# A change to a kernel

A Trainium2 kernel in raw Bass. Each change is traced through the code before it is run; then its result is given, and at the end why.

## The inputs

From the reference program:

~~~python
D_MODEL = 1024
BATCH = 1
SEQ = 512
DEPTH = 2
HEAD_DIM = 64
N_HEADS_A = 8
N_HEADS_B = 8
N_KV_HEADS_B = 2
DILATED_BRANCHES = ((128, 1), (512, 4), (2048, 16))
WINDOW_B = 128
REL_BUCKETS = 32
REL_MAX_DIST = 1024
N_REL_HEADS = N_HEADS_A + N_HEADS_B
D_ATTN_IN = (3 * N_HEADS_A + N_HEADS_B + 2 * N_KV_HEADS_B) * HEAD_DIM
D_ATTN_OUT = (N_HEADS_A + N_HEADS_B) * HEAD_DIM
RWKV_HEAD = 64
RWKV_HEADS = D_MODEL // RWKV_HEAD
DECAY_LORA = 64
AAA_LORA = 64
GATE_LORA = 128
D_FF = 4 * D_MODEL
N_ATTN_LAYERS = (DEPTH + 1) // 2
N_RWKV_LAYERS = DEPTH // 2
NORM_EPS = 1e-6
GN_EPS = 64e-5
NEG_INF = -1e30
F32 = jnp.float32
DEPTH_2 = 1
PLE_DIM = 256
S5_WIDTH = 512
S5_GROUP = 16
S5_GROUPS = S5_WIDTH // S5_GROUP
S5_STATE = 64
S5_DT_MIN = 1e-3
S5_DT_MAX = 1e-1
LRU_WIDTH = 1280
LRU_HEADS = 10
LRU_HEAD_DIM = LRU_WIDTH // LRU_HEADS
LRU_C = 8.0
CONV_WIDTH = 4
IN_COLS = 2 * S5_WIDTH + 2 * LRU_WIDTH + 2 * D_MODEL
_drawn_inputs = setup_inputs
def setup_inputs(seed=0):
    out = dict(first_inputs(seed))
    for name, value in second_inputs(seed + 1).items():
        if name != "x":
            out[name + "_2"] = value
    return out
def setup_inputs(seed=0):
    import zlib
    import numpy as np
    out = dict(_drawn_inputs(seed))
    spreads = {}
    factors = {'attn_sink': 8.0,
     'rk_gn_b': 4.613,
     'rk_w1': 5.709,
     'rk_w2': 6.013,
     's5_a_re_2': 64.0,
     's5_a_im_2': 37.576,
     's5_log_dt_2': 45.056,
     's5_b_re_2': 52.864,
     's5_b_im_2': 54.632,
     's5_c_re_2': 52.768,
     's5_c_im_2': 51.952,
     'conv_b_2': 5.697,
     'lru_b_a_2': 44.761,
     'lru_b_x_2': 8.0,
     'g_post_2': 2.849}
    for name, (base, spread) in spreads.items():
        noise = np.random.default_rng([zlib.crc32(name.encode()), seed]).standard_normal(out[name].shape)
        drawn = base * np.exp(spread * noise) if base else spread * noise
        out[name] = __import__('jax').numpy.asarray(drawn.astype(out[name].dtype))
    for name, factor in factors.items():
        out[name] = (out[name] * factor).astype(out[name].dtype)
    return out
~~~

## The kernel

This version passes the check below. Parts that the changes do not touch are left out, as marked.

~~~python
from contextlib import ExitStack
import numpy as np
import concourse.bass as bass
from concourse import mybir
P = 128
SEQ = 512
D = 1024
DT = D // P
FF = 4 * D
FT = FF // P
HEAD = 64
NORM_EPS = 1e-6
# ... lines 13 to 15 left out
UPB = 8
RING = 4
AHEAD = 2
BLOCK = UPB * P
CH = 64
NCH = SEQ // CH
LEVELS = 6
S5W, S5G, S5N = 512, 32, 64
ST = S5G * S5N // P
XT = S5W // P
LRUW = 1280
LT = LRUW // P
CONV = 4
# ... lines 29 to 52 left out
def plan():
    first_block, first_tile, last_tile, split_count = {}, {}, [], []
    tile = split = 0
    for name, n, k in DENSE:
        first_block[name], first_tile[name] = len(last_tile), tile
        units = n * k
        for b in range(-(-units // UPB)):
            last = min(units, (b + 1) * UPB) - 1
# ... lines 61 to 66 left out
SHAPE = {name: (n, k) for name, n, k in DENSE}
# ... lines 68 to 79 left out
for _name, _n in [("norm_g", 8 * DT), ("mu_prev", 6 * DT), ("mu_next", 6 * DT), ("k_k", DT), ("k_a", DT),
# ... lines 81 to 83 left out
                  ("sink", 16)]:
    COLS[_name] = _at
    _at += _n
# ... lines 87 to 95 stand in the diff
def constants():
    c = np.zeros((P, NCONST), np.float32)
    def put(name, a):
        c[:, CONSTS[name]:CONSTS[name] + a.shape[1]] = a
    heads = np.kron(np.eye(P // HEAD), np.ones((HEAD, HEAD)))
    put("mean", np.full((P, P), 1.0 / D))
# ... lines 102 to 107 stand in the diff
    def both(m):
        return np.concatenate([m, m], axis=0)
    def level(rows_first, l):
        w = 1 << l
        same = (row // (2 * w)) == (col // (2 * w))
        low, high = (row, col) if rows_first else (col, row)
        return same & (low // w % 2 == 0) & (high // w % 2 == 1)
    put("eye", both(np.eye(CH)))
# ... lines 116 to 122 stand in the diff
    d = np.arange(2 * SEQ) - (SEQ - 1)
    n = np.abs(d)
    nf = np.maximum(n, 1).astype(np.float32)
# ... lines 126 to 135 left out
def program(nc, t, out):
    ctx = ExitStack()
    with ctx:
# ... lines 139 to 141 left out
        def sem(name):
            if name not in sems:
                sems[name] = ctx.enter_context(nc.semaphore(name))
            return sems[name]
        def rounded(name, buf, width, first=0, dtype=F32R):
# ... lines 147 to 176 left out
        def bank(b, width=SEQ):
            return ps[:, b * SEQ:b * SEQ + width]
# ... lines 179 to 186 left out
        def const(name, i=0, width=P):
            return consts[:, CONSTS[name] + i * width:CONSTS[name] + (i + 1) * width]
        def square_tile(n, x):
            return u_tile(x) if n % 2 else sq[:, x % 2 * SEQ:(x % 2 + 1) * SEQ]
        def of_head(a, e):
            return a[e * HEAD:(e + 1) * HEAD, :]
        def chunks(a):
            return a.rearrange("p (c s) -> p c s", c=NCH)
        def mask(name, i):
            return const(name, i, CH).unsqueeze(1).to_broadcast([P, NCH, CH])
# ... lines 197 to 199 left out
        def derived(at, n=1):
# ... lines 201 to 247 left out
        FEATURES, SCORES = ["al", "ro", "ka", "be", "kd", "g"], ["L", "Ma", "Mb", "Mr", "T", "TT", "LM"]
        feats = [[{name: spare.pop(0) for name in FEATURES} for _ in range(2)] for _ in range(2)]
        R = [{name: spare.pop(0) for name in SCORES} for _ in range(2)]
# ... lines 251 to 256 left out
        v_alone = [sq[:, e * SEQ:(e + 1) * SEQ] for e in range(2)]
        v_st = R[1]["TT"]
        w_alone, u_alone, *s_alone = [[[alone_b[d][e][:, k * CH:(k + 1) * CH] for e in range(2)] for d in range(2)]
                                      for k in range(4)]
        p_end = [[take(NCH) for _ in range(2)] for _ in range(2)]
# ... lines 262 to 270 left out
        def unit(u_, m, c):
            n, d = u_
            return n(2 * m, d * m + c)
        def by_scores(u_, c):
            n, d = u_
            return n(15, 8 * d + c)
# ... lines 277 to 393 left out
        def _(pe):
# ... lines 395 to 437 left out
                    nc.tensor.matmul(bank(7), const("mean"), square_tile(n, x),
                                     start=x == 0, stop=x == DT - 1).then_inc(sem("sq_used"), 1)
# ... lines 440 to 528 left out
                nc.tensor.matmul(bank(6 + x % 2), const("head_sum"), sq[:, x % 2 * SEQ:(x % 2 + 1) * SEQ],
                                 start=True, stop=True).then_inc(sem("kk_summed"), 1)
# ... lines 531 to 540 left out
            def each(out, a, alone):
                pe.nop(nofuse=True)
                for c in range(NCH):
                    for e in range(2):
# ... lines 545 to 556 stand in the diff
                for at in range(0, SEQ, P):
                    mm = nc.tensor.transpose(out[:, at:at + P], a[:, at:at + P], const("ident"))
                return mm
            def level_product(out, a, pad, l, h):
                pe.nop(nofuse=True)
                of = pad.rearrange("p (e m b h w) -> p e m b h w", e=2, m=NCH, h=2, w=1 << l)
                for m in range(NCH):
                    rows, block = slice(m % 2 * CH, (m % 2 + 1) * CH), slice(m // 2 * P, (m // 2 + 1) * P)
                    to = out[rows, block].rearrange("p (e b h w) -> p e b h w", e=2, h=2, w=1 << l)
                    mm = nc.tensor.matmul(to[:, :, :, h, :], a[:, m * CH:(m + 1) * CH], of[:, :, m, :, h, :],
                                          start=True, stop=True)
                return mm
            A, B, C, O = [[bank(4 * d + x) for d in range(2)] for x in range(4)]
            def hidden_out(f, step):
                n, d = f
                pe.wait_ge(sem("lora2_landed"), n(16, 16))
# ... lines 573 to 589 stand in the diff
            def slot(k, F, s, S, o, Q, f, o_freed):
                d = k[1] if k else 1 - s[1]
                r, q = R[d], 1 - d
                def chunk(j):
                    c = j if q == 0 else NCH - 1 - j
                    return slice(c * CH, (c + 1) * CH)
                def scan_w(j):
# ... lines 597 to 599 left out
                    if j == 0:
                        pe.wait_ge(sem("masked_v"), unit(s, 3, 3))
                        pe.wait_ge(sem("turned"), unit(s, 2, 2))
                        pe.wait_ge(sem("v_turned"), s[0](1, 1))
                    else:
                        pe.wait_ge(sem("state_ready"), unit(s, 7, j))
                    pe.nop(nofuse=True)
                    for e in range(2):
                        rows = slice(e * HEAD, (e + 1) * HEAD)
                        if j == 0:
                            mm = nc.tensor.matmul(A[q][rows, 0:CH], R[q]["Ma"][:, at], v_alone[e][:, at],
                                                  start=True, stop=True)
                        else:
# ... lines 613 to 626 stand in the diff
                    at = chunk(j)
                    if j == 0:
                        pe.wait_ge(sem("t_updated"), unit(s, 5, 5))
                    pe.wait_ge(sem("w_taken"), unit(s, 8, j + 1))
                    pe.nop(nofuse=True)
                    for e in range(2):
# ... lines 633 to 664 stand in the diff
                        for e in range(2):
                            nc.tensor.matmul(A[q][e * HEAD:(e + 1) * HEAD, 0:CH], R[q]["Ma"][:, nxt], v_alone[e][:, nxt],
                                             start=True, stop=False)
                def level_x(l):
                    if not k:
                        return
# ... lines 671 to 677 stand in the diff
                    level_product(A[d], r["LM"], r["T_pad"], l, new_columns(d)).then_inc(sem("x_ready"), 1)
                def level_t(l):
                    if not k:
# ... lines 681 to 686 stand in the diff
                        return
                    pe.wait_ge(sem("t_updated"), unit(k, 5, l))
                    turned_blocks(C[d], r["T"]).then_inc(sem("tt_ready"), 1)
                scan_w(0)
                if k:
# ... lines 692 to 731 stand in the diff
                    scan_u(l + 2)
                    level_t(l)
# ... lines 734 to 758 stand in the diff
                slot((n, 1), G[1], (n, 0), G[0], (prev, 1) if prev else None, H[1], (nxt, 0) if nxt else None, None)
            first, last = (lambda per, c=0: c), (lambda per, c=0: (DT - 1) * per + c)
            hidden_out((first, 0), 0)
            for step in (1, 2):
                pe.wait_ge(sem("z_taken"), step)
                hidden_out((first, 0), step)
            pe.wait_ge(sem("z_taken"), 3)
            over_pairs(pe, pair)
# ... lines 767 to 775 stand in the diff
            mlp(1, 6)
            mean_square(8)
            def s5_in(p):
# ... lines 779 to 783 left out
                for x in range(2):
                    for j in (2 * p, 2 * p + 1):
                        m, rows = j // 4, slice(j % 4 * 32, j % 4 * 32 + 32)
                        mm = nc.tensor.matmul(bank(2 + 2 * (j % 2) + x), s5b[rows, (2 * m + x) * P:(2 * m + x + 1) * P],
                                              tile(s5x, m)[rows, :], start=True, stop=True)
                mm.then_inc(sem("s5_in"), 1)
            def s5_out(p):
# ... lines 791 to 794 left out
                for n in range(4):
                    for j in (2 * p, 2 * p + 1):
                        rows = slice(j % 4 * 32, j % 4 * 32 + 32)
# ... lines 798 to 800 left out
                        mm = nc.tensor.matmul(bank(6 + m % 2)[rows, :], w, v, start=n == 0, stop=n == 3)
# ... lines 802 to 834 left out
        def _(act):
# ... lines 836 to 851 left out
                nc.scalar.activation(rstd[:, :], bank(7), ACT.Sqrt, bias=const("eps", 0, 1)).then_inc(sem("rms_ready"), 1)
# ... lines 853 to 1011 left out
            for x in range(DT):
# ... lines 1013 to 1015 left out
                nc.scalar.activation(sq[:, x % 2 * SEQ:(x % 2 + 1) * SEQ], tile(kTr, x), ACT.Square,
                                     scale=col("k_k", x)).then_inc(sem("kk_squared"), 1)
# ... lines 1018 to 1022 left out
            def alone(dst, src, name):
                for e in range(2):
                    ins = nc.scalar.activation(of_head(dst[e], e), of_head(src, e), ACT.Copy)
                ins.then_inc(sem(name), 1)
            act.wait_ge(sem("alone_zeroed"), 10)
            def decay_in(f, F):
                n, d = f
                act.wait_ge(sem("z_ready"), unit(f, 3, 1))
                nc.scalar.activation(F["al"], bank(4 * (1 - d) + 3), ACT.Sigmoid, bias=pair_col("w0", n, d)
                                     ).then_inc(sem("z_taken"), 1)
            def rate_in(f, F):
                n, d = f
                act.wait_ge(sem("z_ready"), unit(f, 3, 2))
                nc.scalar.activation(F["be"], bank(4 * (1 - d) + 3), ACT.Sigmoid, bias=pair_col("a0", n, d)
                                     ).then_inc(sem("z_taken"), 1)
            def gate_in(f, F):
                act.wait_ge(sem("z_ready"), unit(f, 3, 3))
                nc.scalar.activation(F["g"], bank(4 * (1 - f[1]) + 3), ACT.Copy).then_inc(sem("z_taken"), 1)
            def decays(f, F):
                act.wait_ge(sem("decay_summed"), unit(f, 1, 1))
                nc.scalar.activation(F["ka"], F["ro"], ACT.Exp, scale=DECAY).then_inc(sem("decays_ready"), 1)
                nc.scalar.activation(F["al"], F["al"], ACT.Exp, scale=-DECAY).then_inc(sem("decays_ready"), 1)
                act.wait_ge(sem("decays_ready"), unit(f, 3, 1))
                nc.scalar.activation(F["ro"], F["ro"], ACT.Exp, scale=-DECAY).then_inc(sem("decays_ready"), 1)
            def spread_al(f, F):
                act.wait_ge(sem("al_ready"), unit(f, 1, 1))
                alone(R[f[1]]["al_alone"], F["al"], "spread")
# ... lines 1050 to 1063 stand in the diff
                    if not s:
# ... lines 1065 to 1070 stand in the diff
                        ins = nc.scalar.activation(cut(of_head(r["X_pad"][:, p * SEQ:(p + 1) * SEQ], p), l, new_columns(d)),
                                                   cut(of_head(bank(4 * d), p), l, new_columns(d)), ACT.Copy)
                    ins.then_inc(sem("x_taken"), 1)
                def level_turn(l):
                    act.wait_ge(sem("tt_ready"), unit(k, 5, l + 1))
                    nc.scalar.activation(cut(r["TT"], l, 1 - new_columns(d)), cut(bank(4 * d + 2), l, 1 - new_columns(d)),
                                         ACT.Copy).then_inc(sem("tt_taken"), 1)
                scan_w(0)
# ... lines 1079 to 1143 stand in the diff
            mlp(1, 6)
            for b in range(AHEAD):
                split_high(FIRST_BLOCK["w_in"] + b)
# ... lines 1147 to 1149 left out
            for n, (name, x) in enumerate(IN_TILES):
# ... lines 1151 to 1154 left out
                if name == "s5x":
                    nc.scalar.activation(tile(s5x, x), src, ACT.Copy).then_inc(y_taken, 1)
                elif name == "lrux":
                    nc.scalar.activation(lrux[:, x * LPAD + CONV - 1:(x + 1) * LPAD], src, ACT.Copy).then_inc(y_taken, 1)
# ... lines 1159 to 1218 left out
        def _(dve):
            V_ = nc.vector
# ... lines 1221 to 1252 left out
            TT, TS, STT = V_.tensor_tensor, V_.tensor_scalar, V_.scalar_tensor_tensor
# ... lines 1254 to 1419 left out
            def decay_sums(f, F):
                d = f[1]
                dve.wait_ge(sem("z_taken"), unit(f, 3, 1))
                src, dst = (F["al"], F["ro"]) if d == 0 else (F["al"][:, ::-1], F["ro"][:, ::-1])
                V_.tensor_tensor_scan(dst, const("carry", 0, SEQ), src, 0.0, ALU.mult, ALU.add
                                      ).then_inc(sem("decay_scanned"), 1)
                dve.wait_ge(sem("decay_scanned"), unit(f, 1, 1))
                TT(F["al"], F["ro"], F["al"], ALU.subtract).then_inc(sem("decay_summed"), 1)
            def key_factor(f, F):
                n = f[0]
                dve.wait_ge(sem("z_taken"), unit(f, 3, 2))
                TS(F["kd"], F["be"], pair_col("k_a", n), der[:, bass.ds(n(1, OMKA), 1)], ALU.mult, ALU.add
                   ).then_inc(sem("kd_factor"), 1)
            def decayed(f, F, ends_at):
                n, d = f
                dve.wait_ge(sem("decays_ready"), unit(f, 3, 3))
                V_.tensor_copy(ends_at[d], ends(F["ro"], d)).then_inc(sem("p_end_ready"), 1)
                STT(out=F["al"], in0=F["al"], scalar=-1.0, in1=pair_tile(kk, n), op0=ALU.mult, op1=ALU.mult
# ... lines 1438 to 1446 stand in the diff
            def out_inverse(o, F, part):
                dve.wait_ge(sem("deviation"), unit(o, 1, 1))
                at = slice(part * SEQ // 2, (part + 1) * SEQ // 2)
                V_.reciprocal(F["ka"][:, at], F["ka"][:, at]).then_inc(sem("deviation_inverse"), 1)
            def out_scaled(o, F):
                n, d = o
                dve.wait_ge(sem("deviation_inverse"), unit(o, 2, 2))
                TT(F["al"], F["al"], F["ka"], ALU.mult).then_inc(sem("o_scaled"), 1)
                dve.wait_ge(sem("o_scaled"), unit(o, 1, 1))
                dve.wait_ge(sem("bonus_done"), unit(o, 1, 1))
                STT(out=F["al"], in0=F["al"], scalar=pair_col("gn_w", n), in1=F["ro"], op0=ALU.mult, op1=ALU.add
                    ).then_inc(sem("with_bonus"), 1)
                dve.wait_ge(sem("with_bonus"), unit(o, 1, 1))
                STT(out=F["al"] if d else pair_tile(rT, n), in0=F["al"], scalar=pair_col("gn_b", n), in1=F["g"],
                    op0=ALU.add, op1=ALU.mult).then_inc(sem("dir_gated"), 1)
# ... lines 1462 to 1468 stand in the diff
                    if not s:
                        return
                    dve.wait_ge(sem("u_ready"), unit(s, 8, j + 1))
# ... lines 1472 to 1486 stand in the diff
                def level_t(l):
                    dve.wait_ge(sem("dt_ready"), unit(k, 5, l))
                    to = cut(r["T"], l, new_columns(d))
                    TT(to, to, cut(bank(4 * d + 1), l, new_columns(d)), ALU.add).then_inc(sem("t_updated"), 1)
                def level_pad(l):
                    for e in range(2):
                        to = cut(of_head(r["T_alone"][e], e), l, new_columns(d))
                        ins = TT(to, to, cut(of_head(bank(4 * d + 1), e), l, new_columns(d)), ALU.add)
# ... lines 1495 to 1552 stand in the diff
            out_scaled((last, 1), G[1])
            post_norm(5, ("norm_g", 5 * DT), kTr)
# ... lines 1555 to 1558 left out
            def convolve(x):
# ... lines 1560 to 1564 left out
                for n in range(1, CONV):
                    ins = STT(out=part if n < CONV - 1 else conv[x], in0=tap(n), scalar=col("conv_w", n * LT + x),
# ... lines 1567 to 1569 left out
                    else:
                        ins.then_inc(sem("conv_ready"), 1)
# ... lines 1572 to 1646 left out
        def _(pool):
# ... lines 1648 to 1698 left out
            def rates(f, F):
                n = f[0]
                pool.wait_ge(sem("kd_factor"), unit(f, 1, 1))
                pool.nop(nofuse=True)
                G.tensor_tensor(F["kd"], F["kd"], pair_tile(kTr, n), ALU.mult).then_inc(sem("kd_ready"), 1)
                G.tensor_tensor(F["be"], F["be"], pair_tile(kk, n), ALU.mult).then_inc(sem("rate_kk"), 1)
            def scaled_keys(f, F):
                pool.wait_ge(sem("decays_ready"), unit(f, 3, 3))
                pool.wait_ge(sem("rate_kk"), unit(f, 1, 1))
                G.tensor_tensor(F["be"], F["be"], F["ka"], ALU.mult).then_inc(sem("be_ready"), 1)
                pool.wait_ge(sem("be_ready"), unit(f, 1, 1))
                pool.wait_ge(sem("kd_ready"), unit(f, 1, 1))
                G.tensor_tensor(F["ka"], F["ka"], F["kd"], ALU.mult).then_inc(sem("features_p"), 1)
            eye = const("eye", 0, CH).unsqueeze(1).to_broadcast([P, NCH, CH])
            def slot(k, before, f, E):
# ... lines 1714 to 1720 stand in the diff
                pool.wait_ge(sem("l_copied"), unit(k, 1, 1))
                level_mask(1)
                if d == 0:
                    if before:
                        pool.wait_ge(sem("dt_ready"), unit(before, 5, 5))
                        pool.nop(nofuse=True)
                    G.tensor_copy(v_st, pair_tile(vTr, k[0])).then_inc(sem("v_staged"), 1)
                if f:
                    rates(f, E)
                for l in range(2, LEVELS):
                    pool.wait_ge(sem("x_ready"), unit(k, 5, l - 1))
                    level_mask(l)
                    if f and l == 4:
                        scaled_keys(f, E)
            def pair(parity, n, prev, nxt):
                here, there = feats[parity], feats[1 - parity]
                slot((n, 0), (prev, 1) if prev else None, (n, 1), here[1])
                slot((n, 1), None, (nxt, 0) if nxt else None, there[0])
            first = lambda per, c=0: c
            for a in alone_a + alone_b + [v_alone]:
                for e in range(2):
                    G.memset(a[e], 0.0).then_inc(sem("alone_zeroed"), 1)
            rates((first, 0), feats[0][0])
# ... lines 1744 to 1777 left out
    both = lambda w: np.concatenate([w[0, 0], w[0, 1]], axis=1)
# ... lines 1779 to 1790 left out
        for part, at in (("a", slice(0, half)), ("b", slice(half, FF))):
# ... lines 1792 to 1820 left out
        j, n, rows = g // 2, S5N * (g % 2), g * 16 % P
# ... lines 1822 to 1838 left out
~~~

## The check

Each version is built for the chip and then run in the instruction-level simulator with its race detector on. The run must end, and the outputs must be finite and agree with the reference within bounds. A version can fail by a data race, a semaphore race, a deadlock, NaN or inf, wrong values, a read of memory that it has not written, or a refusal by the build. The simulator fills memory that was never written with NaN and refuses most reads of bytes that still belong to an earlier tile.

## Change 1, to the kernel above

~~~diff
--- before.py
+++ after.py
@@ -87,9 +87,9 @@
 NCOLS = _at
 CONSTS = {}
 _at = 0
-for _name, _n in [("mean", P), ("head_sum", P), ("head_mean", P), ("ident", P), ("iota", SEQ), ("carry", SEQ),
+for _name, _n in [("mean", P), ("head_sum", P), ("head_mean", P), ("ident", P), ("center", P), ("iota", SEQ), ("carry", SEQ),
                   ("eye", CH), ("incl", 2 * CH), ("strict", 2 * CH), ("level_n", 2 * CH),
-                  ("level", 2 * LEVELS * CH), ("eps", 4)]:
+                  ("level", 2 * (LEVELS - 1) * CH), ("eps", 4)]:
     CONSTS[_name] = _at
     _at += _n
 NCONST = _at
@@ -102,6 +102,7 @@
     put("head_sum", heads)
     put("head_mean", heads / HEAD)
     put("ident", np.eye(P))
+    put("center", np.eye(P) - heads / HEAD)
     put("iota", np.broadcast_to(np.arange(SEQ, dtype=np.float32), (P, SEQ)))
     put("carry", np.broadcast_to(np.arange(SEQ) % CH != 0, (P, SEQ)))
     row, col = np.arange(CH)[:, None], np.arange(CH)[None, :]
@@ -116,7 +117,7 @@
     put("incl", np.concatenate([both(row <= col), both(row >= col)], axis=1))
     put("strict", np.concatenate([both(row < col), both(row > col)], axis=1))
     put("level_n", np.concatenate([both(level(True, 0)), both(level(False, 0))], axis=1))
-    put("level", np.concatenate([both(level(d == 1, l)) for d in range(2) for l in range(LEVELS)], axis=1))
+    put("level", np.concatenate([both(level(d == 1, l)) for d in range(2) for l in range(1, LEVELS)], axis=1))
     put("eps", np.broadcast_to(np.array([NORM_EPS, GN_EPS, 0.0, 1.0], np.float32), (P, 4)))
     return c
 def bias_constants():
@@ -545,12 +546,12 @@
                         rows, at = slice(e * HEAD, (e + 1) * HEAD), slice(c * CH, (c + 1) * CH)
                         mm = nc.tensor.matmul(out[rows, at], a[:, at], alone[e][:, at], start=True, stop=True)
                 return mm
-            def each_turned(out, a):
+            def each_turned(out, a, by="ident"):
                 pe.nop(nofuse=True)
                 for c in range(NCH):
                     for e in range(2):
                         rows, at = slice(e * HEAD, (e + 1) * HEAD), slice(c * CH, (c + 1) * CH)
-                        mm = nc.tensor.matmul(out[rows, at], a[:, at], const("ident")[:, e * CH:(e + 1) * CH],
+                        mm = nc.tensor.matmul(out[rows, at], a[:, at], const(by)[:, e * CH:(e + 1) * CH],
                                               start=True, stop=True)
                 return mm
             def turned_blocks(out, a):
@@ -573,17 +574,12 @@
                 k = 2 * step + d
                 nc.tensor.matmul(O[1 - d], lora2[:, k * P:(k + 1) * P], [lo_w, lo_w, lo_a, lo_a, lo_g[0], lo_g[1]][k],
                                  start=True, stop=True).then_inc(sem("z_ready"), 1)
-            def out_mean(o, F):
-                pe.wait_ge(sem("o_copied"), unit(o, 1, 1))
-                nc.tensor.matmul(O[o[1]], const("head_mean"), F["al"], start=True, stop=True
-                                 ).then_inc(sem("mean_ready"), 1)
             def out_bonus(o, F):
-                pe.wait_ge(sem("o_centered"), unit(o, 1, 1))
+                pe.wait_ge(sem("deviation"), unit(o, 1, 1))
                 pe.wait_ge(sem("bonus_terms"), unit(o, 1, 1))
                 nc.tensor.matmul(O[o[1]], const("head_sum"), F["kd"], start=True, stop=True
                                  ).then_inc(sem("bonus_ready"), 1)
             def out_variance(o, F):
-                pe.wait_ge(sem("bonus_done"), unit(o, 1, 1))
                 pe.wait_ge(sem("o_squared"), unit(o, 1, 1))
                 nc.tensor.matmul(O[o[1]], const("head_mean"), F["be"], start=True, stop=True
                                  ).then_inc(sem("var_ready"), 1)
@@ -613,14 +609,6 @@
                             mm = nc.tensor.matmul(A[q][rows, 0:CH], S["al"][:, at], s_alone[j % 2][q][e],
                                                   start=False, stop=True)
                     mm.then_inc(sem("w_ready"), 1)
-                    if j == NCH - 1:
-                        return
-                    for e in range(2):
-                        rows = slice(e * HEAD, (e + 1) * HEAD)
-                        nc.tensor.matmul(C[q][rows, 0:CH], S["ka"][:, at], v_alone[e][:, at], start=True, stop=False)
-                        if j:
-                            nc.tensor.matmul(C[q][rows, 0:CH], const("eye", 0, CH), s_alone[j % 2][q][e],
-                                             start=False, stop=False)
                 def scan_u(j):
                     if not s:
                         return
@@ -633,32 +621,41 @@
                         rows = slice(e * HEAD, (e + 1) * HEAD)
                         mm = nc.tensor.matmul(B[q][rows, 0:CH], R[q]["T"][:, at], w_alone[q][e], start=True, stop=True)
                     mm.then_inc(sem("u_ready"), 1)
-                    if j == 0:
-                        if k:
-                            pe.wait_ge(sem("z_taken"), unit(k, 3, 3))
-                        else:
-                            pe.wait_ge(sem("deviation"), unit(o_freed, 1, 1))
-                        pe.nop(nofuse=True)
+                    if j == NCH - 1:
+                        return
                     for e in range(2):
-                        nc.tensor.matmul(O[q][e * HEAD:(e + 1) * HEAD, at], v_alone[e][:, at], R[q]["Mr"][:, at],
-                                         start=True, stop=False)
+                        rows = slice(e * HEAD, (e + 1) * HEAD)
+                        nc.tensor.matmul(C[q][rows, 0:CH], S["ka"][:, at], v_alone[e][:, at], start=True, stop=False)
                         if j:
-                            nc.tensor.matmul(O[q][e * HEAD:(e + 1) * HEAD, at], s_alone[j % 2][q][e], S["ro"][:, at],
+                            nc.tensor.matmul(C[q][rows, 0:CH], const("eye", 0, CH), s_alone[j % 2][q][e],
                                              start=False, stop=False)
                 def scan_s(j):
                     if not s:
                         return
                     at = chunk(j)
                     pe.wait_ge(sem("u_taken"), unit(s, 8, j + 1))
-                    pe.nop(nofuse=True)
                     if j < NCH - 1:
+                        pe.nop(nofuse=True)
                         for e in range(2):
                             mm = nc.tensor.matmul(C[q][e * HEAD:(e + 1) * HEAD, 0:CH], S["be"][:, at], u_alone[q][e],
                                                   start=False, stop=True)
                         mm.then_inc(sem("s_ready_rw"), 1)
+                def scan_o(j):
+                    if not s:
+                        return
+                    at = chunk(j)
+                    if j == 0:
+                        if k:
+                            pe.wait_ge(sem("z_taken"), unit(k, 3, 3))
+                        else:
+                            pe.wait_ge(sem("bonus_done"), unit(o_freed, 1, 1))
+                    pe.nop(nofuse=True)
                     for e in range(2):
-                        mm = nc.tensor.matmul(O[q][e * HEAD:(e + 1) * HEAD, at], u_alone[q][e], R[q]["Mb"][:, at],
-                                              start=False, stop=True)
+                        rows = slice(e * HEAD, (e + 1) * HEAD)
+                        nc.tensor.matmul(O[q][rows, at], v_alone[e][:, at], R[q]["Mr"][:, at], start=True, stop=False)
+                        if j:
+                            nc.tensor.matmul(O[q][rows, at], s_alone[j % 2][q][e], S["ro"][:, at], start=False, stop=False)
+                        mm = nc.tensor.matmul(O[q][rows, at], u_alone[q][e], R[q]["Mb"][:, at], start=False, stop=True)
                     mm.then_inc(sem("o_ready_rw"), 1)
                     if j < NCH - 1:
                         nxt = chunk(j + 1)
@@ -671,7 +668,7 @@
                     pe.wait_ge(sem("level_masked"), unit(k, 5, l))
                     if l == 1:
                         pe.wait_ge(sem("t_alone"), unit(k, 1, 1))
-                        pe.wait_ge(sem("masked_v"), unit(k, 3, 3))
+                        pe.wait_ge(sem("masked_v"), unit(k, 3, 2))
                     else:
                         pe.wait_ge(sem("t_alone_updated"), unit(k, 4, l - 1))
                         pe.wait_ge(sem("x_taken"), unit(k, 5, l - 1))
@@ -681,6 +678,8 @@
                         return
                     pe.wait_ge(sem("x_taken"), unit(k, 5, l))
                     pe.wait_ge(sem("tt_taken"), unit(k, 5, l))
+                    if l == 1:
+                        pe.wait_ge(sem("turned"), unit(k, 2, 1))
                     level_product(B[d], r["TT"], r["X_pad"], l, new_columns(d)).then_inc(sem("dt_ready"), 1)
                 def level_turn(l):
                     if not k:
@@ -692,40 +691,39 @@
                     pe.wait_ge(sem("features_p"), unit(k, 1, 1))
                     pe.wait_ge(sem("spread"), unit(k, 2, 1))
                     each(A[d], F["be"], r["al_alone"]).then_inc(sem("scores_ready"), 1)
-                    pe.wait_ge(sem("spread"), unit(k, 2, 2))
-                    if o:
-                        pe.wait_ge(sem("o_copied"), unit(o, 1, 1))
-                    each(O[d], F["ka"], r["ro_alone"]).then_inc(sem("scores_ready"), 1)
                 scan_u(0)
                 if k:
                     each(C[d], F["ka"], r["al_alone"]).then_inc(sem("scores_ready"), 1)
                 scan_s(0)
+                scan_o(0)
                 scan_w(1)
                 if k:
                     pe.wait_ge(sem("n_copied"), unit(k, 1, 1))
                     each_turned(B[d], r["N"]).then_inc(sem("scores_ready"), 1)
+                scan_u(1)
+                if k:
+                    pe.wait_ge(sem("spread"), unit(k, 2, 2))
                     each(A[d], F["be"], r["ro_alone"]).then_inc(sem("scores_ready"), 1)
-                scan_u(1)
-                if f:
-                    pe.wait_ge(sem("masked_v"), unit(k, 3, 1))
-                    hidden_out(f, 0)
                 scan_s(1)
+                if k:
+                    if o:
+                        pe.wait_ge(sem("o_squared"), unit(o, 1, 1))
+                    each(O[d], F["ka"], r["ro_alone"]).then_inc(sem("scores_ready"), 1)
+                scan_o(1)
                 scan_w(2)
                 if k:
-                    pe.wait_ge(sem("masked_v"), unit(k, 3, 2))
+                    pe.wait_ge(sem("masked_v"), unit(k, 3, 1))
                     pe.wait_ge(sem("t_started"), unit(k, 1, 1))
                     turned_blocks(C[d], r["T"]).then_inc(sem("tt_ready"), 1)
+                scan_u(2)
+                if k:
+                    pe.wait_ge(sem("l_copied"), unit(k, 1, 1))
+                    each_turned(B[d], F["be"]).then_inc(sem("scores_ready"), 1)
+                scan_s(2)
                 if f:
-                    pe.wait_ge(sem("z_taken"), unit(f, 3, 1))
-                    hidden_out(f, 1)
-                scan_u(2)
-                if o:
-                    if f:
-                        pe.wait_ge(sem("z_taken"), unit(f, 3, 2))
-                    elif k:
-                        pe.wait_ge(sem("masked_v"), unit(k, 3, 1))
-                    out_mean(o, Q)
-                scan_s(2)
+                    pe.wait_ge(sem("masked_v"), unit(k, 3, 3))
+                    hidden_out(f, 0)
+                scan_o(2)
                 for l in range(1, LEVELS):
                     scan_w(l + 2)
                     level_x(l)
@@ -734,25 +732,31 @@
                     scan_s(l + 2)
                     if l < LEVELS - 1:
                         level_turn(l)
-                    if o and l == 1:
+                    if f and l == 1:
+                        pe.wait_ge(sem("z_taken"), unit(f, 3, 1))
+                        hidden_out(f, 1)
+                    if o and l == 2:
+                        if f:
+                            pe.wait_ge(sem("z_taken"), unit(f, 3, 2))
+                        elif k:
+                            pe.wait_ge(sem("masked_v"), unit(k, 3, 3))
+                        out_variance(o, Q)
+                    if o and l == 3:
                         out_bonus(o, Q)
-                    if o and l == 2:
-                        out_variance(o, Q)
-                    if f and l == 3:
+                    if f and l == 4:
                         if o:
-                            pe.wait_ge(sem("deviation"), unit(o, 1, 1))
+                            pe.wait_ge(sem("bonus_done"), unit(o, 1, 1))
                         else:
                             pe.wait_ge(sem("z_taken"), unit(f, 3, 2))
                         hidden_out(f, 2)
+                    scan_o(l + 2)
                 if k:
                     pe.wait_ge(sem("tt_taken"), unit(k, 5, 5))
                     each_turned(C[d], F["ka"]).then_inc(sem("scores_ready"), 1)
-                    pe.wait_ge(sem("x_taken"), unit(k, 5, 5))
-                    each_turned(A[d], F["be"]).then_inc(sem("scores_ready"), 1)
                     if d == 0:
-                        pe.wait_ge(sem("t_updated"), unit(k, 5, 5))
+                        pe.wait_ge(sem("z_taken"), unit(f, 3, 3))
                         pe.wait_ge(sem("v_staged"), k[0](1, 1))
-                        each_turned(B[d], v_st).then_inc(sem("scores_ready"), 1)
+                        each_turned(O[d], v_st, "center").then_inc(sem("scores_ready"), 1)
             def pair(parity, n, prev, nxt):
                 G, H = feats[parity], feats[1 - parity]
                 slot((n, 0), G[0], (prev, 1) if prev else None, H[1], (prev, 0) if prev else None, H[0], (n, 1), None)
@@ -767,9 +771,8 @@
             before = lambda per, c=0: (DT - 2) * per + c
             G = feats[(DT - 1) % 2]
             slot(None, None, (last, 1), G[1], (last, 0), G[0], None, (before, 1))
-            out_mean((last, 1), G[1])
+            out_variance((last, 1), G[1])
             out_bonus((last, 1), G[1])
-            out_variance((last, 1), G[1])
             pe.wait_ge(sem("pair_done"), DT)
             dense("o", lambda x: tile(rT, x))
             mean_square(5)
@@ -1050,14 +1053,16 @@
             def spread_ro(f, F):
                 act.wait_ge(sem("features_v"), unit(f, 1, 1))
                 alone(R[f[1]]["ro_alone"], F["ro"], "spread")
-            def out_square(o, F):
-                act.wait_ge(sem("o_centered"), unit(o, 1, 1))
-                nc.scalar.activation(F["be"], F["al"], ACT.Square).then_inc(sem("o_squared"), 1)
+            def out_copy(s, F):
+                act.wait_ge(sem("o_ready_rw"), unit(s, 8, 8))
+                nc.scalar.activation(F["al"], bank(4 * s[1] + 3), ACT.Copy).then_inc(sem("o_copied"), 1)
+            def out_square(s, F):
+                nc.scalar.activation(F["be"], bank(4 * s[1] + 3), ACT.Square).then_inc(sem("o_squared"), 1)
             def out_deviation(o, F):
                 act.wait_ge(sem("var_ready"), unit(o, 1, 1))
                 nc.scalar.activation(F["ka"], bank(4 * o[1] + 3), ACT.Sqrt, bias=const("eps", 1, 1)
                                      ).then_inc(sem("deviation"), 1)
-            def slot(k, F, s, S, o, Q, f, E):
+            def slot(k, F, s, S, o, Q, f, E, s_ends):
                 d = k[1] if k else 1 - s[1]
                 r, q = R[d], 1 - d
                 def scan_w(j):
@@ -1065,6 +1070,15 @@
                         return
                     act.wait_ge(sem("w_ready"), unit(s, 8, j + 1))
                     alone(w_alone[q], bank(4 * q, CH), "w_taken")
+                def scan_s(j):
+                    if not s or j == NCH - 1:
+                        return
+                    c = j if q == 0 else NCH - 1 - j
+                    act.wait_ge(sem("s_ready_rw"), unit(s, 7, j + 1))
+                    for e in range(2):
+                        ins = nc.scalar.activation(of_head(s_alone[(j + 1) % 2][q][e], e), of_head(bank(4 * q + 2, CH), e),
+                                                   ACT.Copy, scale=of_head(s_ends[q][:, c:c + 1], e))
+                    ins.then_inc(sem("state_ready"), 1)
                 def level_x(l):
                     act.wait_ge(sem("x_ready"), unit(k, 5, l))
                     for p in range(2):
@@ -1079,65 +1093,67 @@
                 if k:
                     act.wait_ge(sem("scores_ready"), by_scores(k, 1))
                     nc.scalar.activation(r["N"], bank(4 * d), ACT.Copy).then_inc(sem("n_copied"), 1)
+                scan_s(0)
+                if o:
+                    out_square(o, Q)
+                if k:
+                    spread_ro(k, F)
                 scan_w(1)
                 if k:
-                    act.wait_ge(sem("scores_ready"), by_scores(k, 4))
+                    act.wait_ge(sem("scores_ready"), by_scores(k, 3))
                     nc.scalar.activation(r["L"], bank(4 * d + 1), ACT.Copy).then_inc(sem("l_copied"), 1)
-                if f:
-                    decay_in(f, E)
+                scan_s(1)
+                scan_w(2)
                 if k:
                     act.wait_ge(sem("scores_ready"), by_scores(k, 5))
                     act.wait_ge(sem("t_started"), unit(k, 1, 1))
                     alone(r["T_alone"], r["T"], "t_alone")
-                scan_w(2)
+                scan_s(2)
                 if k:
                     act.wait_ge(sem("tt_ready"), unit(k, 5, 1))
                     nc.scalar.activation(r["TT"], bank(4 * d + 2), ACT.Copy).then_inc(sem("tt_taken"), 1)
-                if f:
-                    rate_in(f, E)
+                    act.wait_ge(sem("scores_ready"), by_scores(k, 6))
+                    nc.scalar.activation(F["be"], bank(4 * d + 1), ACT.Copy).then_inc(sem("turned"), 1)
                 for l in range(1, LEVELS):
                     scan_w(l + 2)
                     if k:
                         level_x(l)
-                        if l < LEVELS - 1:
-                            level_turn(l)
+                    scan_s(l + 2)
+                    if k and l < LEVELS - 1:
+                        level_turn(l)
                     if f and l == 1:
+                        decay_in(f, E)
+                        rate_in(f, E)
+                    if f and l == 2:
                         decays(f, E)
-                    if o and l == 2:
-                        out_square(o, Q)
                     if o and l == 3:
                         out_deviation(o, Q)
-                    if f and l == 3:
+                    if f and l == 4:
                         spread_al(f, E)
-                    if f and l == 4:
-                        gate_in(f, E)
+                if f:
+                    gate_in(f, E)
                 if k:
-                    act.wait_ge(sem("scores_ready"), by_scores(k, 6))
+                    act.wait_ge(sem("scores_ready"), by_scores(k, 7))
                     nc.scalar.activation(F["ka"], bank(4 * d + 2), ACT.Copy).then_inc(sem("turned"), 1)
-                    act.wait_ge(sem("scores_ready"), by_scores(k, 7))
-                    nc.scalar.activation(F["be"], bank(4 * d), ACT.Copy).then_inc(sem("turned"), 1)
                 if s:
-                    act.wait_ge(sem("o_ready_rw"), unit(s, 8, 8))
-                    nc.scalar.activation(S["al"], bank(4 * q + 3), ACT.Copy).then_inc(sem("o_copied"), 1)
+                    out_copy(s, S)
                 if k and d == 0:
                     act.wait_ge(sem("scores_ready"), by_scores(k, 8))
-                    alone(v_alone, bank(4 * d + 1), "v_turned")
-                if f:
-                    spread_ro(f, E)
+                    alone(v_alone, bank(4 * d + 3), "v_turned")
             def pair(parity, n, prev, nxt):
                 G, H = feats[parity], feats[1 - parity]
-                slot((n, 0), G[0], (prev, 1) if prev else None, H[1], (prev, 0) if prev else None, H[0], (n, 1), G[1])
-                slot((n, 1), G[1], (n, 0), G[0], (prev, 1) if prev else None, H[1], (nxt, 0) if nxt else None, H[0])
+                here, there = p_end[parity], p_end[1 - parity]
+                slot((n, 0), G[0], (prev, 1) if prev else None, H[1], (prev, 0) if prev else None, H[0], (n, 1), G[1], there)
+                slot((n, 1), G[1], (n, 0), G[0], (prev, 1) if prev else None, H[1], (nxt, 0) if nxt else None, H[0], here)
             first, last = (lambda per, c=0: c), (lambda per, c=0: (DT - 1) * per + c)
             decay_in((first, 0), feats[0][0])
             rate_in((first, 0), feats[0][0])
             gate_in((first, 0), feats[0][0])
             decays((first, 0), feats[0][0])
             spread_al((first, 0), feats[0][0])
-            spread_ro((first, 0), feats[0][0])
             over_pairs(act, pair)
             G = feats[(DT - 1) % 2]
-            slot(None, None, (last, 1), G[1], (last, 0), G[0], None, None)
+            slot(None, None, (last, 1), G[1], (last, 0), G[0], None, None, p_end[(DT - 1) % 2])
             out_square((last, 1), G[1])
             out_deviation((last, 1), G[1])
             take_out("o", 5, kTr)
@@ -1438,9 +1454,6 @@
                     ).then_inc(sem("al_ready"), 1)
                 dve.wait_ge(sem("p_end_ready"), unit(f, 1, 1))
                 TT(F["ro"], F["ro"], pair_tile(rT, n), ALU.mult).then_inc(sem("features_v"), 1)
-            def out_center(o, F):
-                dve.wait_ge(sem("mean_ready"), unit(o, 1, 1))
-                TT(F["al"], F["al"], bank(4 * o[1] + 3), ALU.subtract).then_inc(sem("o_centered"), 1)
             def out_bonus(o, F):
                 dve.wait_ge(sem("bonus_ready"), unit(o, 1, 1))
                 TT(F["ro"], pair_tile(vTr, o[0]), bank(4 * o[1] + 3), ALU.mult).then_inc(sem("bonus_done"), 1)
@@ -1462,7 +1475,7 @@
                 if d:
                     dve.wait_ge(sem("dir_gated"), unit(o, 1, 1))
                     TT(pair_tile(rT, n), pair_tile(rT, n), F["al"], ALU.add).then_inc(sem("pair_done"), 1)
-            def slot(k, F, s, S, o, Q, f, E, s_ends, f_ends):
+            def slot(k, F, s, S, o, Q, f, E, f_ends):
                 d = k[1] if k else 1 - s[1]
                 r, q = R[d], 1 - d
                 def scan_u(j):
@@ -1472,15 +1485,6 @@
                     for e in range(2):
                         ins = V_.tensor_copy(of_head(u_alone[q][e], e), of_head(bank(4 * q + 1, CH), e))
                     ins.then_inc(sem("u_taken"), 1)
-                def scan_s(j):
-                    if not s or j == NCH - 1:
-                        return
-                    c = j if q == 0 else NCH - 1 - j
-                    dve.wait_ge(sem("s_ready_rw"), unit(s, 7, j + 1))
-                    for e in range(2):
-                        ins = TS(of_head(s_alone[(j + 1) % 2][q][e], e), of_head(bank(4 * q + 2, CH), e),
-                                 of_head(s_ends[q][:, c:c + 1], e), None, ALU.mult)
-                    ins.then_inc(sem("state_ready"), 1)
                 def masked(ready, name, b, kind):
                     dve.wait_ge(sem("scores_ready"), by_scores(k, ready))
                     TT(chunks(r[name]), chunks(bank(4 * d + b)), mask(kind, d), ALU.mult).then_inc(sem("masked_v"), 1)
@@ -1495,58 +1499,48 @@
                     ins.then_inc(sem("t_alone_updated"), 1)
                 scan_u(0)
                 if k:
-                    masked(2, "Mr", 3, "incl")
-                scan_s(0)
-                if k:
                     dve.wait_ge(sem("n_copied"), unit(k, 1, 1))
                     TT(chunks(r["T"]), chunks(r["N"]), mask("level_n", d), ALU.mult).then_inc(sem("n_masked"), 1)
-                    masked(3, "Ma", 2, "strict")
+                    masked(2, "Ma", 2, "strict")
                 scan_u(1)
                 if k:
                     dve.wait_ge(sem("features_p"), unit(k, 1, 1))
                     STT(out=F["kd"], in0=F["kd"], scalar=pair_col("r_k", k[0]), in1=pair_tile(rT, k[0]), op0=ALU.mult,
                         op1=ALU.mult).then_inc(sem("bonus_terms"), 1)
-                scan_s(1)
+                    masked(4, "Mb", 0, "incl")
+                scan_u(2)
                 if k:
-                    masked(5, "Mb", 0, "incl")
-                if f:
-                    decay_sums(f, E)
-                scan_u(2)
-                scan_s(2)
-                if f:
-                    key_factor(f, E)
-                if o:
-                    out_center(o, Q)
+                    masked(5, "Mr", 3, "incl")
                 for l in range(1, LEVELS):
                     scan_u(l + 2)
                     if k:
                         level_t(l)
-                    scan_s(l + 2)
                     if k and l < LEVELS - 1:
                         level_pad(l)
-                    if o and l == 2:
+                    if f and l == 1:
+                        decay_sums(f, E)
+                    if f and l == 2:
+                        key_factor(f, E)
+                    if f and l == 3:
+                        decayed(f, E, f_ends)
+                    if o and l == 4:
                         out_bonus(o, Q)
-                    if f and l == 2:
-                        decayed(f, E, f_ends)
-                    if o and l in (3, 4):
-                        out_inverse(o, Q, l - 3)
+                        out_inverse(o, Q, 0)
                 if o:
+                    out_inverse(o, Q, 1)
                     out_scaled(o, Q)
             def pair(parity, n, prev, nxt):
                 G, H = feats[parity], feats[1 - parity]
                 here, there = p_end[parity], p_end[1 - parity]
-                slot((n, 0), G[0], (prev, 1) if prev else None, H[1], (prev, 0) if prev else None, H[0], (n, 1), G[1],
-                     there, here)
-                slot((n, 1), G[1], (n, 0), G[0], (prev, 1) if prev else None, H[1], (nxt, 0) if nxt else None, H[0],
-                     here, there)
+                slot((n, 0), G[0], (prev, 1) if prev else None, H[1], (prev, 0) if prev else None, H[0], (n, 1), G[1], here)
+                slot((n, 1), G[1], (n, 0), G[0], (prev, 1) if prev else None, H[1], (nxt, 0) if nxt else None, H[0], there)
             first, last = (lambda per, c=0: c), (lambda per, c=0: (DT - 1) * per + c)
             decay_sums((first, 0), feats[0][0])
             key_factor((first, 0), feats[0][0])
             decayed((first, 0), feats[0][0], p_end[0])
             over_pairs(dve, pair)
             G = feats[(DT - 1) % 2]
-            slot(None, None, (last, 1), G[1], (last, 0), G[0], None, None, p_end[(DT - 1) % 2], None)
-            out_center((last, 1), G[1])
+            slot(None, None, (last, 1), G[1], (last, 0), G[0], None, None, None)
             out_bonus((last, 1), G[1])
             for part in range(2):
                 out_inverse((last, 1), G[1], part)
@@ -1714,7 +1708,7 @@
                 d = k[1]
                 r = R[d]
                 def level_mask(l):
-                    G.tensor_tensor(chunks(r["LM"]), chunks(r["L"]), mask("level", d * LEVELS + l), ALU.mult
+                    G.tensor_tensor(chunks(r["LM"]), chunks(r["L"]), mask("level", d * (LEVELS - 1) + l - 1), ALU.mult
                                     ).then_inc(sem("level_masked"), 1)
                 pool.wait_ge(sem("n_masked"), unit(k, 1, 1))
                 G.tensor_tensor(chunks(r["T"]), chunks(r["T"]), eye, ALU.add).then_inc(sem("t_started"), 1)
~~~

### Trace

1. The diff, in order.
- Constants: `center` adds P = 128 columns. `level` drops from 2·6·64 to 2·5·64 columns.
- PE helpers: `each_turned` gains `by`, `out_mean` goes, and bonus now follows variance.
- PE scan: the C product moves from `scan_w` to `scan_u`. The O products and the next A start move to `scan_o`.
- PE slot: scores are renumbered (1 A, 2 C, 3 B from N, 4 A, 5 O, 6 B from be, 7 C from ka, 8 O from v). `hidden_out` and bonus move to other levels.
- ACT: gains `out_copy` and `scan_s`. `out_square` reads PSUM. `spread_ro`, `decay_in`, `rate_in`, `gate_in` and `decays` move.
- DVE: loses `out_center` and `scan_s`. `decay_sums`, `key_factor` and `decayed` move into levels 1, 2 and 3.
- Pool: only the `level` mask index changes.

2. Constants. Growth is 128 − 128 = 0 columns. The mask index `d * (LEVELS - 1) + l - 1` runs 0..4 for d = 0 and 5..9 for d = 1, which matches `for l in range(1, LEVELS)` within each d. This closes.

3. Does the centring keep the mathematics? `center` is I − heads/64, symmetric and block diagonal, so v leaves `each_turned(O[d], v_st, "center")` without its mean per head. w, u, s and O are linear in `v_alone`, so the output has zero mean over the 64 values. `out_bonus` still reads the uncentred `pair_tile(vTr, ...)`. This closes.

4. Score counts. `by_scores` gives n(15, 8d + c). A d = 0 slot has 8 increments and d = 1 has 7, total 15. ACT reads N at 1, L at 3, be at 6, ka at 7 and v at 8. DVE reads Ma at 2, Mb at 4 and Mr at 5. Each matches its bank in the PE list.

5. Bank reuse in direction d.
- A: score 4 follows `n_copied`, and `level_x(1)` waits `masked_v` 2 (Mb).
- B: score 6 follows `l_copied`, and `level_t(1)` waits `turned` 1.
- C: `turned_blocks` waits `masked_v` 1 (Ma).
- O: score 5 waits `o_squared`, `hidden_out(f, 0)` waits `masked_v` 3, and v waits `z_taken` 3. The next `scan_w(0)` waits `v_turned`.
No uncovered overwrite is found.

6. Scan buffers, j = 0, 3, 7.
- PE issues w, u, s, o, then the next w. `scan_u(0)` opens C and `scan_s(0)` closes it, raising `s_ready_rw` to 1. ACT then writes `s_alone[1]`.
- At j = 3 ACT writes `s_alone[0]` after `s_ready_rw` 4. Its last reader, `scan_o(2)`, is earlier on PE, and matmuls complete in program order by the Trainium skill's TensorE page.
- At j = 7 C is skipped and `scan_o(7)` gives `o_ready_rw` 8.
- `p_end`: ACT passes `there`, then `here`, as DVE did. `spread_ro` waited for `features_v`, which DVE raises after the `p_end` copy. The buffers close.

7. Outputs. `out_copy` waits for `o_ready_rw` 8, and `out_square` follows it on the strict-FIFO ACT queue, reading the same held bank. `out_variance` waits for `o_squared`, `out_bonus` for `deviation`, and `hidden_out(f, 2)` for `bonus_done`. At l = 3 ACT issues the deviation from l = 2's variance, and at l = 4 DVE takes the bonus from l = 3's product. No cycle lies here.

8. Moved feature work. `decay_in` at l = 1 needs `z_ready` 1, which PE raises before `scan_o(2)`. `rate_in` needs `z_ready` 2, from PE at the end of l = 1. `decay_sums` at l = 1 needs only `z_taken` 1. These proceed.

9. Who waits for `key_factor`? It raises `kd_factor`. Pool's `rates(f, E)` begins with `pool.wait_ge(sem("kd_factor"), unit(f, 1, 1))`. Pool's slot order is unchanged: `level_mask(1)`, the v staging, `if f: rates(f, E)`, and only then `for l in range(2, LEVELS)` with `level_mask(l)`. Before the change, DVE ran `key_factor(f, E)` ahead of its level loop. Can DVE still reach it before Pool masks level 2?

10. First slot by hand, k = (0, 0), f = (0, 1).
- `kd_factor` is 1 from the prologue's `key_factor((first, 0), ...)`. The wait for f is unit(f, 1, 1) = n(2, 2) = 2.
- Pool raises `level_masked` to 1, stages v, then stops in `rates` for `kd_factor` ≥ 2.
- Level 1 completes: PE `level_x(1)` needs `level_masked` 1, ACT copies X, PE gives `dt_ready` 1, and DVE gives `t_updated` 1 and the pad.
- Level 2: PE `level_x(2)` executes `pe.wait_ge(sem("level_masked"), unit(k, 5, l))`, which is 2. The value is 1, so PE stops.
- ACT `level_x(2)` waits for `x_ready` 2 and stops.
- DVE at l = 2 calls `level_t(2)` first: `dve.wait_ge(sem("dt_ready"), unit(k, 5, l))`, value 2. PE raises that in its own `level_t(2)`, after `level_x(2)`. `if f and l == 2: key_factor(f, E)` stands behind this wait.

11. Could another increment break the ring? The printed increment of `level_masked` is in Pool's `level_mask`, reached for l = 2 only after `rates`. The printed increment of `kd_factor` is in `key_factor`, with the prologue's one already counted. Waits block their own queue and Pool does not pass `rates`. The ring is Pool (`kd_factor` 2) → DVE (`dt_ready` 2) → PE (`level_masked` 2) → Pool, with no timing in it.

12. Weighing. Constants, operands, banks and scan buffers show no earlier fault on the printed lines; the aliases of `N`, `al_alone` and `ro_alone` are left out. The ring closes in the first slot, on every schedule, before any output exists. The forecast is a deadlock at level 2 of the first slot, caused by `key_factor` having moved behind `level_t(2)` while Pool still needs it before `level_mask(2)`.

Verdict before the run: it deadlocks (chance of passing: 2 in 100).

### Result

The version deadlocked.

~~~text
DeadlockException: Deadlock detected!
simulate(): machine quiescent with 29 timeline(s) still parked — deadlock:
  core 0 I-11426: parked on SemWait { wait: SyncWait { sync_type: semaphore, id: 163, ant_name: Some("x_ready"), wait_mode: sem_ge_imm, wait_value: Some(2), wait_reg: None }, receive_overhead_ns: 8 }
  core 0 I-14794: parked on SemWait { wait: SyncWait { sync_type: semaphore, id: 167, ant_name: Some("dt_ready"), wait_mode: sem_ge_imm, wait_value: Some(2), wait_reg: None }, receive_overhead_ns: 7 }
[cut]
~~~

## Trying a fix

Step 10 of the trace found this fault. The message, cut after two of its 29 parked timelines, fits it: `x_ready` value 2 is the wait of ACT's and Pool's next level work, `dt_ready` value 2 that of DVE's `level_t(2)`. A repair must let Pool mask past level 2 before `rates` waits for `kd_factor`.

~~~diff
--- before.py
+++ after.py
@@ -1720,9 +1720,9 @@
                         pool.nop(nofuse=True)
                     G.tensor_copy(v_st, pair_tile(vTr, k[0])).then_inc(sem("v_staged"), 1)
-                if f:
-                    rates(f, E)
                 for l in range(2, LEVELS):
                     pool.wait_ge(sem("x_ready"), unit(k, 5, l - 1))
                     level_mask(l)
+                    if f and l == 3:
+                        rates(f, E)
                     if f and l == 4:
                         scaled_keys(f, E)
~~~

Pool now masks levels 2 and 3 before it waits for `kd_factor`, and DVE raises that at the end of its level 2, which needs no later mask. `scaled_keys` still follows `rates` at level 4, its `decays_ready` comes from ACT's level 2, and `features_p` is needed only in the next slot. No count changes. The remaining risk is a race through left-out aliases or a fault in the many moved scan lines that the first slot hid. Chance of passing: 83 in 100.

The patched version passed the check.

The pass confirms in the simulator that the ring was the fault; the patched version was not run on a chip. It cures: `rates` now follows `level_mask(3)`, and no wait is removed or added. It gives up the early place of `rates`, beside level 1. The cause's reading of "ACT's and Pool's next level work" is wrong for Pool: it stood in `rates` at `kd_factor`, and its next `x_ready` wait, at l = 2, asks for 1, so value 2 is ACT's `level_x(2)`. Its "must" is too strict as well: the ring needs only `level_mask(2)` ahead of the `kd_factor` wait, and it would also open if DVE ran `key_factor` ahead of `level_t(2)`, for instance at the end of level 1 (not run).

## Why change 1 failed

The rule comes from the code: a wait holds everything behind it on its queue. Each engine has its own instruction stream and they meet only through semaphores, by the Trainium skill's architecture page, so a chip would hang too (not run). In the passing kernel DVE ran `key_factor` before its level loop, as ACT did `rate_in`, so Pool could pass `rates` without waiting for any level product.

The trace in hindsight. The forecast was right, by the true cause. Steps 9 to 11 decided it, and they hold. Step 12 names the aliases of `N`, `al_alone` and `ro_alone` as resting on left-out lines. The deadlock settled only the ring: the findings of steps 2 to 8 on the centred v, the score counts, the banks and the moved scan buffers were not tested to the end by that run. The patched version keeps those parts of change 1 and passed the check, which supports them in the simulator.

To carry over. When a producer moves to a later level of one engine's loop, find each engine that waits for it and check what that engine still has to issue, behind the wait, for the levels up to and including the producer's new one.
